# A change to a kernel

A Trainium2 kernel in Tile. Each change is traced through the code before it is run; then its result is given, and at the end why.

## The inputs

From the reference program:

~~~python
D_MODEL = 1024
BATCH = 1
SEQ = 256
DEPTH = 2
HEAD_DIM = 64
D_MIX = D_MODEL
D_FF = 2752
EPS = 1e-6
NEG_INF = -1e30
BLOCK = 128
CONV_CH = D_MODEL // 2
CONV_WIDTH = 31
SWA_Q_HEADS = (D_MIX - CONV_CH) // HEAD_DIM
SWA_KV_HEADS = 2
SWA_GROUP = SWA_Q_HEADS // SWA_KV_HEADS
SWA_WINDOW = 128
EVEN_IN = 2 * CONV_CH + (SWA_Q_HEADS + 2 * SWA_KV_HEADS) * HEAD_DIM
DIL_HEADS = 8
DIL_PAIRS = ((128, 1), (512, 4), (2048, 16))
POOL_CH = D_MIX - DIL_HEADS * HEAD_DIM
POOL_SIZES = (2, 4, 8, 16)
POOL_GROUP = POOL_CH // len(POOL_SIZES)
ODD_IN = 3 * DIL_HEADS * HEAD_DIM + POOL_CH
N_EVEN = (DEPTH + 1) // 2
N_ODD = DEPTH // 2
kernel_name = "hybrid_conv_swa_dilated_pool_macaron"
_drawn_inputs = setup_inputs
def setup_inputs(seed: int = 0) -> dict:
    key = jax.random.key(seed)
    ks = jax.random.split(key, 24)
    def nrm(k, shape, scale):
        return scale * jax.random.normal(k, shape, jnp.float32)
    return {
        "x": nrm(ks[0], (BATCH, SEQ, D_MODEL), 1.0),
        "norm_g": 1.0 + nrm(ks[1], (DEPTH, 3, D_MODEL), 0.05),
        "ffn_w_gate": nrm(ks[2], (DEPTH, 2, D_MODEL, D_FF), D_MODEL ** -0.5),
        "ffn_w_up": nrm(ks[3], (DEPTH, 2, D_MODEL, D_FF), D_MODEL ** -0.5),
        "ffn_w_down": nrm(ks[4], (DEPTH, 2, D_FF, D_MODEL), D_FF ** -0.5),
        "ev_w_in": nrm(ks[5], (N_EVEN, D_MODEL, EVEN_IN), D_MODEL ** -0.5),
        "ev_w_out": nrm(ks[6], (N_EVEN, D_MIX, D_MODEL), D_MIX ** -0.5),
        "ev_conv_w": nrm(ks[7], (N_EVEN, CONV_WIDTH, CONV_CH), CONV_WIDTH ** -0.5),
        "ev_conv_b": nrm(ks[8], (N_EVEN, CONV_CH), 0.02),
        "ev_ln_g": 1.0 + nrm(ks[9], (N_EVEN, CONV_CH), 0.05),
        "ev_ln_b": nrm(ks[10], (N_EVEN, CONV_CH), 0.02),
        "ev_q_norm_g": 1.0 + nrm(ks[11], (N_EVEN, HEAD_DIM), 0.05),
        "ev_k_norm_g": 1.0 + nrm(ks[12], (N_EVEN, HEAD_DIM), 0.05),
        "ev_sinks": nrm(ks[13], (N_EVEN, SWA_Q_HEADS), 0.5),
        "od_w_in": nrm(ks[14], (N_ODD, D_MODEL, ODD_IN), D_MODEL ** -0.5),
        "od_w_out": nrm(ks[15], (N_ODD, D_MIX, D_MODEL), D_MIX ** -0.5),
        "od_q_norm_g": 1.0 + nrm(ks[16], (N_ODD, HEAD_DIM), 0.05),
        "od_k_norm_g": 1.0 + nrm(ks[17], (N_ODD, HEAD_DIM), 0.05),
        "od_pool_w": nrm(ks[18], (N_ODD, len(POOL_SIZES), POOL_GROUP, POOL_GROUP), POOL_GROUP ** -0.5),
        "od_pool_scale": 1.0 + nrm(ks[19], (N_ODD, POOL_CH), 0.05),
    }
def setup_inputs(seed=0):
    import zlib
    import numpy as np
    out = dict(_drawn_inputs(seed))
    spreads = {}
    factors = {'ev_conv_b': 3.124,
     'ev_ln_b': 6.3,
     'ev_q_norm_g': 8.0,
     'ev_k_norm_g': 8.0,
     'ev_sinks': 28.922,
     'od_q_norm_g': 8.0,
     'od_k_norm_g': 8.0,
     'od_pool_scale': 3.209}
    for name, (base, spread) in spreads.items():
        noise = np.random.default_rng([zlib.crc32(name.encode()), seed]).standard_normal(out[name].shape)
        drawn = base * np.exp(spread * noise) if base else spread * noise
        out[name] = __import__('jax').numpy.asarray(drawn.astype(out[name].dtype))
    for name, factor in factors.items():
        out[name] = (out[name] * factor).astype(out[name].dtype)
    return out
~~~

## The kernel

This version passes the check below.

~~~python
from contextlib import ExitStack
from functools import partial
from itertools import islice
import concourse.bass as bass
import concourse.tile as tile
from concourse import mybir
from concourse._compat import with_exitstack
F32 = mybir.dt.float32
F32R = mybir.dt.float32r
I32 = mybir.dt.int32
AF = mybir.ActivationFunctionType
ALU = mybir.AluOpType
AX = mybir.AxisListType
PSUM = bass.MemoryType.PSUM
EPS = 1e-6
NEG = -1e30
LOW = -3.0e38
D = 1024
S = 256
FF = 2752
TAPS = 31
PAD = TAPS - 1
POOLS = (2, 4, 8, 16)
WB = 4
LAG = 2
CUT = 2
PRIO = 400
PADB = 16
@with_exitstack
def tile_trunk(ctx: ExitStack, tc: tile.TileContext, x, norm_g, w_gate, w_up, w_down,
               ev_in, ev_out, conv_w, conv_b, ln_g, ln_b, ev_qg, ev_kg, sinks,
               od_in, od_out, od_qg, od_kg, pool_w, pool_scale,
               c_ident, c_even, c_odd, c_band, out):
    nc = tc.nc
    const = ctx.enter_context(tc.tile_pool(name="const", bufs=1))
    raws = ctx.enter_context(tc.tile_pool(name="raws", bufs=3))
    splits = ctx.enter_context(tc.tile_pool(name="splits", bufs=WB))
    acts = ctx.enter_context(tc.tile_pool(name="acts", bufs=1))
    work = ctx.enter_context(tc.tile_pool(name="work", bufs=1))
    small = ctx.enter_context(tc.tile_pool(name="small", bufs=2))
    psum = ctx.enter_context(tc.tile_pool(name="psum", bufs=1, space=PSUM))
    def slot(name, half="h"):
        return acts.tile([128, 512], F32, name=name, tag="st" + half, bufs=12)
    def bank(name):
        return psum.tile([128, 512], F32, name=name, tag="mm", bufs=4)
    def sbank(name):
        return psum.tile([128, 512], F32, name=name, tag="sc", bufs=2)
    def tbank(name):
        return psum.tile([128, 512], F32, name=name, tag="tr", bufs=2)
    def nat(name):
        return work.tile([128, 512], F32, name=name, tag="nat", bufs=8)
    def sm(name, n):
        return small.tile([128, n], F32, name=name, tag=f"s{n}", bufs=8 if n < 8 else 3)
    ident = const.tile([128, 128], F32, name="ident")
    nc.gpsimd.dma_start(out=ident, in_=c_ident)
    vec_n = nat("vec_n")[:48, 0:128]
    nc.scalar.dma_start(out=vec_n, in_=norm_g.rearrange("l n (c p) -> (l n c) p", p=128))
    xs = [[const.tile([128, 512], F32, name=f"x{t}{d}") for d in range(2)] for t in range(2)]
    for d in range(2):
        for t in range(2):
            nc.sync.dma_start(out=xs[t][d], in_=x[0, t * 128:(t + 1) * 128, d * 512:(d + 1) * 512])
    vec_o = nat("vec_o")[:20, 0:128]
    vec_c = nat("vec_c")[:124, 0:128]
    sink_b = const.tile([128, 8], F32, name="sink_b")
    m_even = const.tile([128, 256], F32, name="m_even")
    m_odd = const.tile([128, 256], F32, name="m_odd")
    pw = const.tile([128, 4, 128], F32, name="pw")
    def columns(src, rows, name):
        ps = tbank("ps_" + name)
        nc.tensor.transpose(ps[:, :rows], src, ident[:rows, :rows])
        dst = const.tile([128, rows], F32, name=name)
        nc.vector.tensor_copy(dst, ps[:, :rows])
        return dst
    g_n = columns(vec_n, 48, "g_n")
    plan = []
    def add_unit(shape, parts):
        plan.append((shape, parts))
    def ffn_units(l, f):
        for fg in range(5):
            for w in (w_gate, w_up):
                for kh in range(2):
                    add_unit((4, 512), [(0, 128, slice(0, 512),
                             w[l, f, kh * 512:(kh + 1) * 512, fg * 512:(fg + 1) * 512])])
        for kh in range(2):
            add_unit((4, 384), [
                (0, 128, slice(192 * i, 192 * i + 192), w[l, f, kh * 512:(kh + 1) * 512, 2560:2752])
                for i, w in enumerate((w_gate, w_up))])
        for d in range(2):
            for fg in range(5):
                add_unit((4, 512), [(0, 128, slice(0, 512),
                         w_down[l, f, fg * 512:(fg + 1) * 512, d * 512:(d + 1) * 512])])
            add_unit((2, 512), [("tail", 0, slice(0, 512), w_down[l, f, 2560:2752, d * 512:(d + 1) * 512])])
    def in_units(w, cuts):
        for cut in cuts:
            for kh in range(2):
                parts, at = [], 0
                for c0, n in cut:
                    parts.append((0, 128, slice(at, at + n), w[0, kh * 512:(kh + 1) * 512, c0:c0 + n]))
                    at += n
                add_unit((4, at), parts)
    def out_units(w, permuted):
        for kh in (1, 0):
            for d in range(2):
                ws = w[0, kh * 512:(kh + 1) * 512, d * 512:(d + 1) * 512]
                if kh and permuted:
                    add_unit((4, 512), [(64 * s, 64 * s + 64, slice(0, 512), ws[s * 256:(s + 1) * 256])
                                        for s in range(2)])
                else:
                    add_unit((4, 512), [(0, 128, slice(0, 512), ws)])
    EV_CUTS = (((512, 256), (0, 256)), ((768, 256), (256, 256)), ((1024, 512),), ((1536, 256),))
    OD_CUTS = (((0, 512),), ((512, 512),), ((1024, 512),), ((1536, 512),))
    ffn_units(0, 0)
    ev0 = len(plan)
    in_units(ev_in, EV_CUTS)
    out_units(ev_out, True)
    ffn_units(0, 1)
    ffn_units(1, 0)
    od0 = len(plan)
    in_units(od_in, OD_CUTS)
    out_units(od_out, False)
    ffn_units(1, 1)
    on_pool = set(range(od0 + 10, od0 + 15))
    ready = []
    cursor = [0]
    def prepare(n):
        while len(ready) < min(n, len(plan)):
            run(unit())
    def unit():
        i = len(ready)
        steps = []
        (kc, cols), parts = plan[i]
        raw = raws.tile([128, 4, 512], F32, name="raw")
        hi = splits.tile([128, 4, 512], F32R, name="hi", tag="hi")
        lo = splits.tile([128, 4, 512], F32R, name="lo", tag="lo")
        tail = parts[0][0] == "tail"
        sub = nc.gpsimd if i in on_pool else nc.vector
        cut = 1 if i < 2 else CUT
        pieces = [(k, k + cut) for k in range(0, kc, cut)]
        if not tail:
            for k0, k1 in [(0, kc)] if i >= 2 else pieces:
                for p0, p1, cs, src in parts:
                    nc.sync.dma_start(out=raw[p0:p1, k0:k1, cs],
                                      in_=src.rearrange("(c p) n -> p c n", p=p1 - p0)[:, k0:k1])
            for k0, k1 in [(0, kc)] if i in on_pool else pieces:
                r, h, o = (w[:, k0:k1, :cols] for w in (raw, hi, lo))
                steps.append(partial(nc.scalar.activation, h, r, AF.Copy))
                steps.append(partial(sub.tensor_tensor, o, r, h.bitcast(F32), op=ALU.subtract))
        else:
            src = parts[0][3]
            nc.sync.dma_start(out=raw[:, 0], in_=src[0:128])
            for p in (0, 64):
                nc.sync.dma_start(out=raw[p:p + 64, 1], in_=src[128:192])
            steps.append(partial(nc.scalar.activation, hi[:, 0:2], raw[:, 0:2], AF.Copy))
            steps.append(partial(sub.tensor_tensor, lo[:, 0:2], raw[:, 0:2], hi[:, 0:2].bitcast(F32),
                                 op=ALU.subtract))
        ready.append((hi, lo))
        return steps
    def take():
        prepare(cursor[0] + WB)
        cursor[0] += 1
        return ready[cursor[0] - 1]
    def product(ps, lh, ll, hi, lo, cols, chunks, start, stop):
        for f in products(ps, lh, ll, hi, lo, cols, chunks, start, stop):
            f()
    def products(ps, lh, ll, hi, lo, cols, chunks, start, stop):
        seq = []
        for pn, k in chunks:
            seq += [(lh[:, k], hi[:, k, :cols])]
            if pn == 128:
                seq += [(ll[:, k], hi[:, k, :cols])]
        for pn, k in chunks:
            seq += [(lh[:pn, k], lo[:pn, k, :cols])]
        return [partial(nc.tensor.matmul, ps[:, :cols], a, b, start=start and i == 0, stop=stop and i == len(seq) - 1)
                for i, (a, b) in enumerate(seq)]
    FULL = [(128, k) for k in range(4)]
    def split_tile(*args, **kw):
        pair, steps = split_steps(*args, **kw)
        run(steps)
        return pair
    def split_steps(src, name, gain=None, tag="st", bufs=12):
        steps = []
        hi = acts.tile([128, 4, 128], F32R, name=name + "h", tag=tag + "h", bufs=bufs)
        lo = acts.tile([128, 4, 128], F32R, name=name + "l", tag=tag + "l", bufs=bufs)
        if gain is not None:
            xg = work.tile([128, 4, 128], F32, name="xg", tag="nat", bufs=8)
            steps.append(partial(nc.vector.tensor_tensor, xg, src, gain.unsqueeze(2).to_broadcast([128, 4, 128]),
                                 op=ALU.mult))
            src = xg
        steps.append(partial(nc.scalar.activation, hi, src, AF.Copy))
        steps.append(partial(nc.vector.tensor_tensor, lo, src, hi.bitcast(F32), op=ALU.subtract))
        return (hi, lo), steps
    def transposed(src, n=4, name="pt"):
        ps = tbank(name)
        for j in range(n):
            nc.tensor.transpose(ps[:, j * 128:(j + 1) * 128], src[:, j * 128:(j + 1) * 128], ident)
        return ps.rearrange("p (c q) -> p c q", c=4)
    def inv_sqrt(ss, scale, n, eng=nc.vector):
        v, a, r = sm("nv", n), sm("na", n), sm("nr", n)
        y = small.tile([128, n], I32, name="ny", tag=f"y{n}", bufs=2)
        eng.tensor_scalar(v, ss, scale, EPS, op0=ALU.mult, op1=ALU.add)
        eng.tensor_scalar(y, v.bitcast(I32), -0.5, float(0x5F3759DF), op0=ALU.mult, op1=ALU.add)
        eng.tensor_scalar(v, v, -0.5, None, op0=ALU.mult)
        cur = y.bitcast(F32)
        for i in range(3):
            eng.tensor_tensor(a, cur, cur, op=ALU.mult)
            eng.tensor_tensor(a, a, v, op=ALU.mult)
            if eng is nc.vector:
                eng.scalar_tensor_tensor(r, a, 1.5, cur, op0=ALU.add, op1=ALU.mult)
            else:
                eng.tensor_scalar(a, a, 1.5, None, op0=ALU.add)
                eng.tensor_tensor(r, cur, a, op=ALU.mult)
            cur = r
        return r
    def norm_split(n, t, d, xt):
        ts = slice(t * 128, t * 128 + 128)
        src, gain = transposed(xs[t][d]), g_n[:, n * 8 + 4 * d:n * 8 + 4 * d + 4]
        xg = work.tile([128, 4, 128], F32, name="xg", tag="nat", bufs=8)
        hi, lo = xt[:, 0, :, ts], xt[:, 1, :, ts]
        return [partial(nc.vector.tensor_tensor, xg, src, gain.unsqueeze(2).to_broadcast([128, 4, 128]), op=ALU.mult),
                partial(nc.scalar.activation, hi, xg, AF.Copy),
                partial(nc.vector.tensor_tensor, lo, xg, hi.bitcast(F32), op=ALU.subtract)]
    def norm_square(t, d, ss):
        nc.scalar.activation(nat("junk"), xs[t][d], AF.Square, accum_out=ss[:, 2 * t + d:2 * t + d + 1])
    def rstd_of(ss, eng):
        s2 = sm("s2", 2)
        sv = ss.rearrange("p (t d) -> p t d", d=2)
        eng.tensor_tensor(s2, sv[:, :, 0], sv[:, :, 1], op=ALU.add)
        r = inv_sqrt(s2, 1.0 / D, 2, eng)
        return [r[:, t:t + 1] for t in range(2)]
    class Norm:
        def __init__(self, n):
            self.n, self.ss, self.xt = n, sm("ss", 4), {}
        def steps(self, t, d):
            if d not in self.xt:
                self.xt[d] = acts.tile([128, 2, 4, S], F32R, name="xt", tag="xt", bufs=2)
            return norm_split(self.n, t, d, self.xt[d])
        def part(self, t, d):
            run(self.steps(t, d))
            norm_square(t, d, self.ss)
        def finish(self, eng=nc.gpsimd):
            self.r = rstd_of(self.ss, eng)
        def parities(self):
            ps = tbank("rT")
            for t in range(2):
                nc.tensor.transpose(ps[:, t * 128:t * 128 + 128], self.r[t].to_broadcast([128, 128]), ident)
            rp, junk = sm("rp", 2), nat("junk")
            for r in range(2):
                nc.vector.tensor_tensor(junk[:, 0:128], ps[:, r:S:2], ident, op=ALU.mult)
                nc.vector.tensor_reduce(rp[:, r:r + 1], junk[:, 0:128], axis=AX.X, op=ALU.add)
            return rp
    HALVES = [slice(t * 128, t * 128 + 128) for t in range(2)]
    PARITY = [slice(r, S, 2) for r in range(2)]
    def projects(xp, cols, tokens=HALVES):
        ps = [bank(f"pj{t}") for t in range(2)]
        def steps():
            for kh in range(2):
                hi, lo = take()
                for t in range(2):
                    h, l = (xp.xt[kh][:, i, :, tokens[t]] for i in range(2))
                    yield from products(ps[t], h, l, hi, lo, cols, FULL, kh == 0, kh == 1)
        return ps, steps()
    def project(xp, cols):
        ps, steps = projects(xp, cols)
        run(steps)
        return ps
    def run(steps, n=None):
        if isinstance(steps, list):
            for _ in range(len(steps) if n is None else min(n, len(steps))):
                steps.pop(0)()
        else:
            for f in islice(steps, n):
                f()
    def warm(func, src):
        t = sm("warm", 1)
        nc.scalar.activation(t, src, func)
    def ffn(xp, nxt, then=None):
        hts = [[None, None] for _ in range(6)]
        for fg in range(6):
            n = 512 if fg < 5 else 192
            if fg < 5:
                g = project(xp, 512)
                gs = [g[t] for t in range(2)]
            else:
                g = project(xp, 384)
                gs = [g[t][:, :192] for t in range(2)]
            sg = []
            for t in range(2):
                s = nat("sg")
                nc.scalar.activation(s[:, :n], gs[t], AF.Silu, scale=xp.r[t])
                sg.append(s)
            if fg == 5 and then is not None:
                warm(then, s[:, 0:1])
            us = project(xp, 512) if fg < 5 else [g[t][:, 192:384] for t in range(2)]
            for t in range(2):
                h = nat("h")
                nc.vector.scalar_tensor_tensor(h[:, :n], us[t] if fg == 5 else us[t][:, :], xp.r[t], sg[t][:, :n],
                                               op0=ALU.mult, op1=ALU.mult)
                if fg < 5:
                    hts[fg][t] = split_tile(transposed(h), "ht")
                else:
                    nc.vector.tensor_copy(h[:, 192:256], h[:, 128:192])
                    ps = transposed(h, 2)
                    hi = acts.tile([128, 4, 128], F32R, name="hth", tag="sth", bufs=12)
                    lo = acts.tile([128, 4, 128], F32R, name="htl", tag="stl", bufs=12)
                    nc.scalar.activation(hi[:, 0:1], ps[:, 0:1], AF.Copy)
                    nc.scalar.activation(hi[:64, 1], ps[:64, 1], AF.Copy)
                    nc.scalar.activation(lo[64:, 1], ps[64:, 1], AF.Copy)
                    nc.vector.tensor_tensor(lo[:, 0], ps[:, 0], hi[:, 0].bitcast(F32), op=ALU.subtract)
                    nc.vector.tensor_tensor(hi[64:, 1], ps[64:, 1], lo[64:, 1].bitcast(F32), op=ALU.subtract)
                    hts[fg][t] = (hi, lo)
        for d in range(2):
            ys = [bank(f"y{t}") for t in range(2)]
            for fg in range(6):
                hi, lo = take()
                chunks = FULL if fg < 5 else [(128, 0), (64, 1)]
                for t in range(2):
                    h, l = hts[fg][t]
                    product(ys[t], h, l, hi, lo, 512, chunks, fg == 0, fg == 5)
            for t in range(2):
                with tc.high_priority(offset=PRIO):
                    nc.vector.scalar_tensor_tensor(xs[t][d], ys[t], 0.5, xs[t][d], op0=ALU.mult, op1=ALU.add)
                after(nxt, t, d)
    def after(nxt, t, d):
        with tc.high_priority(offset=PRIO):
            after_(nxt, t, d)
    def after_(nxt, t, d):
        if nxt is None:
            nc.sync.dma_start(out=out[0, t * 128:(t + 1) * 128, d * 512:(d + 1) * 512], in_=xs[t][d])
        else:
            nxt.part(t, d)
            if t == 1 and d == 1:
                nxt.finish()
    def head_sums(ps, r, heads, ss, name):
        n = heads * 64
        q, sq = nat(name), nat("sq")
        nc.scalar.activation(sq[:, :n], ps[:, :n], AF.Square, scale=r)
        nc.scalar.activation(q[:, :n], ps[:, :n], AF.Copy, scale=r)
        nc.vector.tensor_reduce(ss, sq[:, :n].rearrange("p (h e) -> p h e", e=64), axis=AX.X, op=ALU.add)
        return q
    def head_norm(q, rh, heads, paired=False):
        n = heads * 64
        if not paired:
            v = q[:, :n].rearrange("p (h e) -> p h e", e=64)
            nc.vector.tensor_tensor(v, v, rh.unsqueeze(2).to_broadcast([128, heads, 64]), op=ALU.mult)
            return q
        qn = nat("qn")
        v = q.rearrange("p (s c e) -> p s c e", s=2, e=64)
        w = qn.rearrange("p (c s e) -> p s c e", s=2, e=64)
        for s in range(2):
            nc.vector.tensor_tensor(w[:, s], v[:, s], rh[:, 4 * s:4 * s + 4].unsqueeze(2).to_broadcast([128, 4, 64]),
                                    op=ALU.mult)
        return qn
    def attention(qT, vn, kchunk, vcol, mask, first, fill, last=lambda nm: None):
        nm = work.tile([128, 8, 2], F32, name="nm", tag="nm", bufs=1)
        ls = work.tile([128, 8, 2], F32, name="ls", tag="ls", bufs=1)
        os_ = [bank(f"o{t}") for t in range(2)]
        p, pT = {}, {}
        def scores(i):
            c, s = divmod(i, 2)
            pr, cq = slice(64 * s, 64 * s + 64), slice(c * 128, (c + 1) * 128)
            sc = sbank("sc")
            kk = kchunk(c)[pr]
            nc.tensor.matmul(sc[:, 0:256], qT[1][pr, cq], kk, start=True, stop=True)
            nc.tensor.matmul(sc[:, 256:384], qT[0][pr, cq], kk[:, 0:128], start=True, stop=True)
            p[i] = work.tile([128, 384], F32, name="p", tag="p", bufs=4)
            init = -LOW if first is None else first(c, s)
            for t, ks, m in ((1, slice(0, 256), mask), (0, slice(256, 384), mask[:, 128:256])):
                nc.vector.tensor_tensor_reduce(p[i][:, ks], sc[:, ks], m, -1.0, init, ALU.add, ALU.min,
                                               nm[:, i, t:t + 1])
            for t, ks in ((1, slice(0, 256)), (0, slice(256, 384))):
                nc.scalar.activation(p[i][:, ks], p[i][:, ks], AF.Exp, bias=nm[:, i, t:t + 1], scale=-1.0,
                                     accum_out=ls[:, i, t:t + 1])
        def turn(i):
            ps = tbank("pp")
            for j in range(3):
                nc.tensor.transpose(ps[:, j * 128:(j + 1) * 128], p[i][:, j * 128:(j + 1) * 128], ident)
            pT[i] = work.tile([128, 3, 128], F32, name="pT", tag="pT", bufs=3)
            nc.scalar.activation(pT[i], ps[:, 0:384].rearrange("p (c q) -> p c q", c=3), AF.Copy)
        def values(i):
            oc, vc = slice(64 * i, 64 * i + 64), vcol(*divmod(i, 2))
            nc.tensor.matmul(os_[1][:, oc], pT[i][:, 0], vn[0][:, vc], start=True, stop=False)
            nc.tensor.matmul(os_[1][:, oc], pT[i][:, 1], vn[1][:, vc], start=False, stop=True)
            nc.tensor.matmul(os_[0][:, oc], pT[i][:, 2], vn[0][:, vc], start=True, stop=True)
        for i in range(8 + LAG + 1):
            if i < 8:
                scores(i)
            if 0 <= i - LAG < 8:
                turn(i - LAG)
            if 0 <= i - LAG - 1 < 8:
                values(i - LAG - 1)
            fill(i)
            if i == 7:
                last(nm)
        return os_, nm, ls
    def attention_out(os_, ls, fill=lambda t: None):
        rl = work.tile([128, 8, 2], F32, name="rl", tag="rl", bufs=1)
        nc.vector.reciprocal(rl, ls)
        on = []
        for t in range(2):
            on.append(nat("on"))
            nc.vector.tensor_tensor(on[t].rearrange("p (h e) -> p h e", e=64),
                                    os_[t].rearrange("p (h e) -> p h e", e=64),
                                    rl[:, :, t:t + 1].to_broadcast([128, 8, 64]), op=ALU.mult)
        pts = [transposed(on[t]) for t in range(2)]
        res = []
        for t in range(2):
            fill(t)
            res.append(split_tile(pts[t], "ot"))
        return res
    def mixer_banks():
        return [[bank(f"m{t}{d}") for d in range(2)] for t in range(2)]
    def mixer_first(ys, src):
        for d in range(2):
            hi, lo = take()
            for t in range(2):
                yield from products(ys[t][d], *src[t], hi, lo, 512, FULL, True, False)
    def mixer_last(ys, src, nxt):
        units = [take() for d in range(2)]
        n = 4 // len(src[0])
        todo = []
        for j in range(len(src[0])):
            last = j == len(src[0]) - 1
            for d in range(2):
                hi, lo = units[d]
                for t in range(2):
                    h, l = src[t][j]
                    ks = slice(n * j, n * j + n)
                    product(ys[t][d], h, l, hi[:, ks], lo[:, ks], 512, FULL[:n], False, last)
                    if last:
                        run(todo, len(todo) - 1)
                        nc.vector.tensor_tensor(xs[t][d], ys[t][d], xs[t][d], op=ALU.add)
                        todo.append(partial(after, nxt, t, d))
        return todo
    def q_to_T(qn, gain, dst):
        nc.scalar.activation(dst.rearrange("p (c q) -> p c q", c=4), transposed(qn, 4, "pq"), AF.Copy, scale=gain)
    def k_to_T(kn, gain, n, dst, t):
        ps = transposed(kn, n, "pk")
        for j in range((n + 1) // 2):
            m = min(2, n)
            nc.scalar.activation(dst[j].rearrange("p (c t q) -> p c t q", c=2, t=2)[:, :m, t],
                                 ps[:, 2 * j:2 * j + m], AF.Copy, scale=gain)
    def even_mixer(xp, nxt):
        gv = project(xp, 512)
        with tc.manual_schedule(engines={mybir.EngineType.DVE, mybir.EngineType.PE}):
            todo = even_rest(xp, nxt, gv)
        run(todo)
    def even_rest(xp, nxt, gv):
        uT = [slot("uT") for _ in range(2)]
        vT = [slot("vT", "l").rearrange("p (g q) -> p g q", g=2) for _ in range(2)]
        for c in range(2):
            nc.gpsimd.memset(uT[c][:, 0:PAD], 0.0)
            nc.gpsimd.memset(vT[c][:, :, 0:PADB], 0.0)
        wT = []
        for g in range(4):
            for h in range(4):
                w = slot("wT", "hl"[h % 2]).rearrange("p (j c) -> p j c", c=64)
                nc.gpsimd.tensor_tensor(w, eye2.unsqueeze(1).to_broadcast([128, 8, 64]),
                                        taps2[:, g, 8 * h:8 * h + 8].unsqueeze(2).to_broadcast([128, 8, 64]), op=ALU.mult)
                wT.append(w)
        acc = [work.tile([128, S], F32, name=f"acc{c}", tag=f"acc{c}", bufs=1) for c in range(2)]
        def dve_tap(c, k):
            w = cw[:, k * 4 + c:k * 4 + c + 1]
            src = uT[c][:, k:k + S]
            if k:
                nc.vector.scalar_tensor_tensor(acc[c], src, w, acc[c], op0=ALU.mult, op1=ALU.add)
            else:
                nc.vector.tensor_scalar(acc[c], src, w, vo[:, c:c + 1], op0=ALU.mult, op1=ALU.add)
        def pe_conv():
            pc = sbank("pc")
            for g in range(4):
                for q in range(16):
                    w = wT[4 * g + q // 4][:, 2 * (q % 4):2 * (q % 4) + 2].rearrange("p i c -> p (i c)")
                    yield partial(nc.tensor.matmul, pc[:, g * 128:(g + 1) * 128], w,
                                  vT[g // 2][:, g % 2, q + 1:q + 129], start=q == 0, stop=q == 15)
            for g in range(4):
                yield partial(nc.scalar.activation, cv[:, g], pc[:, g * 128:(g + 1) * 128], AF.Identity,
                              bias=bias2[:, g:g + 1])
        cv = work.tile([128, 4, 128], F32, name="cv", tag="cv", bufs=1)
        taps = [partial(dve_tap, c, k) for k in range(TAPS) for c in range(2)]
        conv = pe_conv()
        def gated(ps, r, dst):
            sg = nat("sg")
            nc.scalar.activation(sg[:, :256], ps[:, 0:256], AF.Sigmoid, scale=r)
            v = [w.rearrange("p (g c) -> p g c", c=64) for w in (ps[:, 256:], sg[:, :256])]
            nc.vector.scalar_tensor_tensor(dst, v[0], r, v[1], op0=ALU.mult, op1=ALU.mult)
        rp = xp.parities()
        u = [nat("u") for t in range(2)]
        for t in range(2):
            gated(gv[t], xp.r[t], u[t][:, :256].rearrange("p (g c) -> p g c", c=64))
        gv, steps = projects(xp, 512, PARITY)
        for t in range(2):
            run(steps, 9)
            pt = transposed(u[t], 2)
            for c in range(2):
                nc.scalar.activation(uT[c][:, PAD + t * 128:PAD + (t + 1) * 128], pt[:, c], AF.Copy)
        run(steps, 6)
        run(taps, 6)
        run(steps)
        run(taps, 8)
        u2 = nat("u2").rearrange("p (g r c) -> p g r c", g=4, r=2)
        for t in range(2):
            gated(gv[t], rp[:, t:t + 1], u2[:, :, t])
        qps, steps = projects(xp, 512)
        run(steps, 12)
        pt = transposed(u2.rearrange("p g r c -> p (g r c)"))
        for j in range(2):
            nc.scalar.activation(vT[j][:, :, PADB:PADB + 128], pt[:, 2 * j:2 * j + 2], AF.Copy)
        run(steps, 12)
        run(taps, 7)
        run(steps)
        run(taps, 6)
        hs = work.tile([128, 20], F32, name="hs", tag="hs", bufs=1)
        qns = [head_sums(qps[t], xp.r[t], 8, hs[:, 8 * t:8 * t + 8], "q") for t in range(2)]
        run(taps, 4)
        kps = project(xp, 256)
        run(taps, 3)
        kns = [head_sums(kps[t], xp.r[t], 2, hs[:, 16 + 2 * t:18 + 2 * t], "k") for t in range(2)]
        rh = inv_sqrt(hs, 1.0 / 64, 20)
        run(conv, 20)
        vn = []
        kT = work.tile([128, 512], F32, name="kT0", tag="kT0", bufs=1)
        qT = [slot("qT", "l") for t in range(2)]
        kns = [head_norm(kns[t], rh[:, 16 + 2 * t:18 + 2 * t], 2) for t in range(2)]
        qns = [head_norm(qns[t], rh[:, 8 * t:8 * t + 8], 8, paired=True) for t in range(2)]
        for t in range(2):
            k_to_T(kns[t], vo[:, 17:18], 1, [kT], t)
        for t in range(2):
            q_to_T(qns[t], gq_e, qT[t])
        for t in range(2):
            v = work.tile([128, 512], F32, name="vn", tag="vn", bufs=2)
            nc.scalar.activation(v[:, :128], kps[t][:, 128:256], AF.Copy, scale=xp.r[t])
            vn.append(v)
        run(conv, 8)
        run(taps, 4)
        def fill(i):
            run(taps, 3)
            run(conv, 6 if i < 3 else 3)
        es = work.tile([128, 8, 2], F32, name="es", tag="es", bufs=1)
        def sink_terms(nm):
            nc.vector.tensor_tensor(es.rearrange("p (c s) t -> p c s t", s=2),
                                    sink_b.rearrange("p (s c) -> p c s", s=2).unsqueeze(3).to_broadcast([128, 4, 2, 2]),
                                    nm.rearrange("p (c s) t -> p c s t", s=2), op=ALU.add)
        os_, nm, ls = attention(qT, vn, lambda c: kT[:, 0:256], lambda c, s: slice(64 * s, 64 * s + 64), m_even,
                                lambda c, s: sink_n[:, 4 * s + c:4 * s + c + 1], fill, sink_terms)
        nc.scalar.activation(es, es, AF.Exp)
        warm(AF.Silu, es[:, 0, 0:1])
        nc.vector.tensor_tensor(ls, ls, es, op=ALU.add)
        run(taps)
        run(conv)
        cps = [sbank("cn") for j in range(2)]
        for r in range(2):
            for c in range(2):
                nc.tensor.transpose(cps[0][:, r * 256 + c * 128:r * 256 + (c + 1) * 128], acc[c][:, PARITY[r]], ident)
        back = cps[1].rearrange("p (i g c) -> p g i c", i=2, g=4)
        for g in range(4):
            nc.tensor.transpose(back[:, g], cv[:, g], ident)
        of = [[cps[0][:, r * 256:(r + 1) * 256], cps[1][:, (1 - r) * 256:(2 - r) * 256]] for r in range(2)]
        o = attention_out(os_, ls)
        st, mv = sm("st", 24), sm("mv", 4)
        for r in range(2):
            for j in range(2):
                nc.vector.bn_stats(st[:, 12 * r + 6 * j:12 * r + 6 * j + 6], of[r][j])
            nc.vector.bn_aggr(mv[:, 2 * r:2 * r + 2], st[:, 12 * r:12 * r + 12])
        r_ = inv_sqrt(mv.rearrange("p (t m) -> p t m", m=2)[:, :, 1], 1.0, 2)
        ys = mixer_banks()
        steps = mixer_first(ys, o)
        run(steps, 20)
        yn = [nat("yn") for r in range(2)]
        for j in range(2):
            for r in range(2):
                nc.vector.tensor_scalar(yn[r][:, j * 256:(j + 1) * 256], of[r][j], mv[:, 2 * r:2 * r + 1], r_[:, r:r + 1],
                                        op0=ALU.subtract, op1=ALU.mult)
        us = [[], []]
        for j in range(2):
            run(steps, 6)
            ps = tbank("yt")
            for c in range(2):
                for r in range(2):
                    nc.tensor.transpose(ps[:, c * 256 + r * 128:c * 256 + r * 128 + 128],
                                        yn[r][:, (2 * j + c) * 128:(2 * j + c + 1) * 128], ident)
            ua = work.tile([128, 2, S], F32, name="ua", tag="nat", bufs=8)
            for c in range(2):
                k = 2 * j + c
                nc.scalar.activation(ua[:, c].rearrange("p (b r) -> p r b", r=2),
                                     ps[:, c * 256:(c + 1) * 256].rearrange("p (r b) -> p r b", r=2),
                                     AF.Silu, scale=vo[:, 4 + k:5 + k], bias=vo[:, 8 + k:9 + k])
            hi, lo = (acts.tile([128, 2, S], F32R, name="ut" + n, tag="st" + n, bufs=12) for n in "hl")
            nc.scalar.activation(hi, ua, AF.Copy)
            nc.vector.tensor_tensor(lo, ua, hi.bitcast(F32), op=ALU.subtract)
            for t in range(2):
                us[t].append([w[:, :, HALVES[t]] for w in (hi, lo)])
        run(steps)
        return mixer_last(ys, us, nxt)
    def odd_mixer(xp, nxt):
        qT, kT = [slot("qT") for t in range(2)], [slot("kT", "l") for j in range(2)]
        band = [slot("band", "hl"[gi % 2])[:, 0:384] for gi in range(4)]
        for gi in range(4):
            nc.gpsimd.dma_start(out=band[gi], in_=c_band[:, gi])
        qk = []
        for name in "qk":
            ps = project(xp, 512)
            ss = work.tile([128, 16], F32, name="hs" + name, tag="hs" + name, bufs=1)
            ns = [head_sums(ps[t], xp.r[t], 8, ss[:, 8 * t:8 * t + 8], name) for t in range(2)]
            rh = inv_sqrt(ss, 1.0 / 64, 16, nc.gpsimd)
            qk.append([head_norm(ns[t], rh[:, 8 * t:8 * t + 8], 8) for t in range(2)])
        for t in range(2):
            q_to_T(qk[0][t], gq_o, qT[t])
        for t in range(2):
            k_to_T(qk[1][t], vo[:, 19:20], 4, kT, t)
        vps = project(xp, 512)
        vn = []
        for t in range(2):
            v = work.tile([128, 512], F32, name="vn", tag="vn", bufs=2)
            nc.scalar.activation(v, vps[t], AF.Copy, scale=xp.r[t])
            vn.append(v)
        ups, steps = projects(xp, 512)
        os_, nm, ls = attention(qT, vn, lambda c: kT[c // 2][:, (c % 2) * 256:(c % 2) * 256 + 256],
                                lambda c, s: slice((2 * c + s) * 64, (2 * c + s) * 64 + 64), m_odd, None,
                                lambda i: run(steps, 6))
        run(steps)
        un = []
        for t in range(2):
            u = nat("un")
            nc.scalar.activation(u, ups[t], AF.Copy, scale=xp.r[t])
            un.append(u)
        us = [[acts.tile([128, 4, 128], F32R, name=f"pu{t}{i}", tag="sth" if i == 0 else "stl", bufs=12)
               for i in range(2)] for t in range(2)]
        for gi in range(4):
            gs = slice(gi * 128, (gi + 1) * 128)
            ps = sbank("pp")
            nc.tensor.matmul(ps[:, 0:256], un[0][:, gs], band[gi][:, 0:256], start=True, stop=False)
            nc.tensor.matmul(ps[:, 128:256], un[1][:, gs], band[gi][:, 256:384], start=False, stop=True)
            pl = work.tile([128, 256], F32, name="pl", tag="pl", bufs=2)
            nc.scalar.activation(pl, ps[:, 0:256], AF.Copy)
            p2 = sbank("p2")
            nc.tensor.matmul(p2[:, 0:256], pw[:, gi], pl, start=True, stop=True)
            sc = vo[:, 12 + gi:13 + gi]
            for t in range(2):
                h, l = us[t]
                src = p2[:, t * 128:(t + 1) * 128]
                nc.scalar.activation(h[:, gi], src, AF.Copy, scale=sc)
                nc.vector.scalar_tensor_tensor(l[:, gi], src, sc, h[:, gi].bitcast(F32), op0=ALU.mult,
                                               op1=ALU.subtract)
        o = attention_out(os_, ls)
        ys = mixer_banks()
        run(mixer_first(ys, us))
        run(mixer_last(ys, [[p] for p in o], nxt))
    n0 = Norm(0)
    with tc.manual_schedule(engines={mybir.EngineType.DVE, mybir.EngineType.Activation}):
        warm(AF.Silu, ident[:, 0:1])
        units = [unit(), unit()]
        xp = [n0.steps(t, 0) for t in range(2)]
        for i in range(3):
            run(xp[0], 1)
            run(xp[1], 1)
        run(units[0], 4)
        xp = [n0.steps(t, 1) for t in range(2)]
        for t in range(2):
            run(xp[t], 1)
            run(units[0], 2)
        for i in range(2):
            for t in range(2):
                run(xp[t], 1)
        run(units[1])
        for d in range(2):
            for t in range(2):
                norm_square(t, d, n0.ss)
        n0.finish(nc.vector)
    q = nc.gpsimd
    for i, v in enumerate((conv_b, ln_g, ln_b, pool_scale)):
        q.dma_start(out=vec_o[4 * i:4 * i + 4, :], in_=v[0].rearrange("(c p) -> c p", p=128))
    for i, v in enumerate((ev_qg, ev_kg, od_qg, od_kg)):
        for h in range(2):
            q.dma_start(out=vec_o[16 + i:17 + i, h * 64:(h + 1) * 64], in_=v)
    q.dma_start(out=vec_c, in_=conv_w[0].rearrange("k (c p) -> (k c) p", p=128))
    q.dma_start(out=sink_b, in_=sinks.to_broadcast([128, 8]))
    nc.sync.dma_start(out=m_even, in_=c_even)
    nc.sync.dma_start(out=m_odd, in_=c_odd)
    nc.sync.dma_start(out=pw, in_=pool_w[0].rearrange("g i o -> i g o"))
    vo = columns(vec_o, 20, "vo")
    cw = columns(vec_c, 124, "cw")
    sink_n = const.tile([128, 8], F32, name="sink_n")
    nc.vector.tensor_scalar(sink_n, sink_b, -1.0, None, op0=ALU.mult)
    gq_e = const.tile([128, 1], F32, name="gq_e")
    gq_o = const.tile([128, 1], F32, name="gq_o")
    nc.vector.tensor_scalar(gq_e, vo[:, 16:17], 0.125, None, op0=ALU.mult)
    nc.vector.tensor_scalar(gq_o, vo[:, 18:19], 0.125, None, op0=ALU.mult)
    eye2 = const.tile([128, 64], F32, name="eye2")
    nc.vector.tensor_tensor(eye2, ident[:, 0:64], ident[:, 64:128], op=ALU.add)
    taps2 = const.tile([128, 4, 32], F32, name="taps2")
    bias2 = const.tile([128, 4], F32, name="bias2")
    nc.vector.memset(taps2, 0.0)
    for g in range(4):
        rows, c = slice(g % 2 * 64, g % 2 * 64 + 64), 2 + g // 2
        for r in range(2):
            to = slice(r * 64, r * 64 + 64)
            nc.vector.tensor_copy(taps2[to, g, 1 - r:32 - r], cw[rows].rearrange("p (k c) -> p k c", c=4)[:, :, c])
            nc.vector.tensor_copy(bias2[to, g:g + 1], vo[rows, c:c + 1])
    phases = [(0, partial(ffn, then=AF.Sigmoid)), (1, even_mixer), (2, ffn), (3, partial(ffn, then=AF.Exp)), (4, odd_mixer),
              (5, ffn)]
    cur = n0
    for n, f in phases:
        nxt = Norm(n + 1) if n < 5 else None
        f(cur, nxt)
        cur = nxt
def _constants():
    import numpy as np
    qi = np.arange(128)[:, None]
    kj = np.arange(256)[None, :]
    dist = qi + 128 - kj
    even = np.where((dist >= 0) & (dist <= 127), 0.0, NEG).astype(np.float32)
    count = (((dist >= 0) & (dist <= 128)).astype(np.int64) + ((dist >= 0) & (dist % 4 == 0))
             + ((dist >= 0) & (dist % 16 == 0)))
    odd = np.where(count > 0, np.log(np.maximum(count, 1)), NEG).astype(np.float32)
    band = np.zeros((128, 4, 384), np.float32)
    s = np.arange(128)[:, None]
    for i, w in enumerate(POOLS):
        t = np.arange(256)[None, :]
        d = t - s
        b = np.where((d >= 0) & (d < w), 1.0 / np.minimum(t + 1, w), 0.0) - (d == 0)
        band[:, i, :256] = b
        d = np.arange(128)[None, :] - s
        band[:, i, 256:] = np.where((d >= 0) & (d < w), 1.0 / w, 0.0) - (d == 0)
    return {"ident": np.eye(128, dtype=np.float32), "even": even, "odd": odd, "band": band}
_INS = ["x", "norm_g", "ffn_w_gate", "ffn_w_up", "ffn_w_down", "ev_w_in", "ev_w_out", "ev_conv_w", "ev_conv_b",
        "ev_ln_g", "ev_ln_b", "ev_q_norm_g", "ev_k_norm_g", "ev_sinks", "od_w_in", "od_w_out", "od_q_norm_g",
        "od_k_norm_g", "od_pool_w", "od_pool_scale"]
_OUTS = [((1, 256, 1024), "float32")]
def kernel(**inputs):
    import numpy as _np
    import concourse.bacc as _bacc
    import concourse.tile as _tile
    from concourse import mybir as _mybir
    from concourse.bass_utils import run_bass_kernel_spmd as _run
    nc = _bacc.Bacc("TRN2", target_bir_lowering=False, num_devices=1)
    arrays, args = {}, []
    given = [(name, inputs[name]) for name in _INS] + list(_constants().items())
    for name, a in given:
        a = _np.ascontiguousarray(a)
        arrays[f"in_{name}_dram"] = a
        args.append(nc.dram_tensor(f"in_{name}_dram", a.shape, _mybir.dt.from_np(a.dtype), kind="ExternalInput").ap())
    for i, (shape, dtype) in enumerate(_OUTS):
        dt = _mybir.dt.from_np(_np.dtype(dtype))
        args.append(nc.dram_tensor(f"out_{i}_dram", shape, dt, kind="ExternalOutput").ap())
    with _tile.TileContext(nc, schedule_with_timeline_sim=True) as tc:
        tile_trunk(tc, *args)
    r = _run(nc, [arrays], core_ids=[0])
    got = tuple(r.results[0][f"out_{i}_dram"] for i in range(len(_OUTS)))
    return got[0]
~~~

## The check

Each version is built for the chip and then run in the instruction-level simulator with its race detector on. The run must end, and the outputs must be finite and agree with the reference within bounds. A version can fail by a data race, a semaphore race, a deadlock, NaN or inf, wrong values, a read of memory that it has not written, or a refusal by the build. The simulator fills memory that was never written with NaN and refuses most reads of bytes that still belong to an earlier tile. Tile gives a tile its slot at its first write; tiles of one tag take their slots in the order in which the code first writes them, while other ready work may be reordered; a deadlock over slots is found when the kernel is built.

## Change 1, to the kernel above

~~~diff
--- before.py
+++ after.py
@@ -107,7 +107,7 @@
                                         for s in range(2)])
                 else:
                     add_unit((4, 512), [(0, 128, slice(0, 512), ws)])
-    EV_CUTS = (((512, 256), (0, 256)), ((768, 256), (256, 256)), ((1024, 512),), ((1536, 256),))
+    EV_CUTS = (((512, 256), (0, 256)), ((1024, 512),), ((1536, 256),), ((768, 256), (256, 256)))
     OD_CUTS = (((0, 512),), ((512, 512),), ((1024, 512),), ((1536, 512),))
     ffn_units(0, 0)
     ev0 = len(plan)
@@ -155,8 +155,8 @@
                                  op=ALU.subtract))
         ready.append((hi, lo))
         return steps
-    def take():
-        prepare(cursor[0] + WB)
+    def take(ahead=WB):
+        prepare(cursor[0] + ahead)
         cursor[0] += 1
         return ready[cursor[0] - 1]
     def product(ps, lh, ll, hi, lo, cols, chunks, start, stop):
@@ -329,7 +329,7 @@
         else:
             nxt.part(t, d)
             if t == 1 and d == 1:
-                nxt.finish()
+                nxt.finish(nc.vector if nxt.n == 1 else nc.gpsimd)
     def head_sums(ps, r, heads, ss, name):
         n = heads * 64
         q, sq = nat(name), nat("sq")
@@ -392,7 +392,7 @@
             if i == 7:
                 last(nm)
         return os_, nm, ls
-    def attention_out(os_, ls, fill=lambda t: None):
+    def attention_out(os_, ls, fill=lambda t: None, first=lambda: None):
         rl = work.tile([128, 8, 2], F32, name="rl", tag="rl", bufs=1)
         nc.vector.reciprocal(rl, ls)
         on = []
@@ -401,6 +401,7 @@
             nc.vector.tensor_tensor(on[t].rearrange("p (h e) -> p h e", e=64),
                                     os_[t].rearrange("p (h e) -> p h e", e=64),
                                     rl[:, :, t:t + 1].to_broadcast([128, 8, 64]), op=ALU.mult)
+        first()
         pts = [transposed(on[t]) for t in range(2)]
         res = []
         for t in range(2):
@@ -415,21 +416,18 @@
             for t in range(2):
                 yield from products(ys[t][d], *src[t], hi, lo, 512, FULL, True, False)
     def mixer_last(ys, src, nxt):
-        units = [take() for d in range(2)]
         n = 4 // len(src[0])
         todo = []
-        for j in range(len(src[0])):
-            last = j == len(src[0]) - 1
-            for d in range(2):
-                hi, lo = units[d]
-                for t in range(2):
-                    h, l = src[t][j]
+        for d in range(2):
+            hi, lo = take(WB - 1)
+            for t in range(2):
+                for j, (h, l) in enumerate(src[t]):
                     ks = slice(n * j, n * j + n)
-                    product(ys[t][d], h, l, hi[:, ks], lo[:, ks], 512, FULL[:n], False, last)
-                    if last:
-                        run(todo, len(todo) - 1)
-                        nc.vector.tensor_tensor(xs[t][d], ys[t][d], xs[t][d], op=ALU.add)
-                        todo.append(partial(after, nxt, t, d))
+                    product(ys[t][d], h, l, hi[:, ks], lo[:, ks], 512, FULL[:n], False, j == len(src[t]) - 1)
+                run(todo)
+                nc.vector.tensor_tensor(xs[t][d], ys[t][d], xs[t][d], op=ALU.add)
+                todo.append(partial(after, nxt, t, d))
+            prepare(cursor[0] + WB - 1)
         return todo
     def q_to_T(qn, gain, dst):
         nc.scalar.activation(dst.rearrange("p (c q) -> p c q", c=4), transposed(qn, 4, "pq"), AF.Copy, scale=gain)
@@ -466,7 +464,7 @@
             else:
                 nc.vector.tensor_scalar(acc[c], src, w, vo[:, c:c + 1], op0=ALU.mult, op1=ALU.add)
         def pe_conv():
-            pc = sbank("pc")
+            pc = bank("pc")
             for g in range(4):
                 for q in range(16):
                     w = wT[4 * g + q // 4][:, 2 * (q % 4):2 * (q % 4) + 2].rearrange("p i c -> p (i c)")
@@ -483,58 +481,59 @@
             nc.scalar.activation(sg[:, :256], ps[:, 0:256], AF.Sigmoid, scale=r)
             v = [w.rearrange("p (g c) -> p g c", c=64) for w in (ps[:, 256:], sg[:, :256])]
             nc.vector.scalar_tensor_tensor(dst, v[0], r, v[1], op0=ALU.mult, op1=ALU.mult)
-        rp = xp.parities()
         u = [nat("u") for t in range(2)]
         for t in range(2):
             gated(gv[t], xp.r[t], u[t][:, :256].rearrange("p (g c) -> p g c", c=64))
-        gv, steps = projects(xp, 512, PARITY)
+        qps, steps = projects(xp, 512)
         for t in range(2):
             run(steps, 9)
             pt = transposed(u[t], 2)
             for c in range(2):
                 nc.scalar.activation(uT[c][:, PAD + t * 128:PAD + (t + 1) * 128], pt[:, c], AF.Copy)
         run(steps, 6)
-        run(taps, 6)
-        run(steps)
-        run(taps, 8)
-        u2 = nat("u2").rearrange("p (g r c) -> p g r c", g=4, r=2)
-        for t in range(2):
-            gated(gv[t], rp[:, t:t + 1], u2[:, :, t])
-        qps, steps = projects(xp, 512)
-        run(steps, 12)
-        pt = transposed(u2.rearrange("p g r c -> p (g r c)"))
-        for j in range(2):
-            nc.scalar.activation(vT[j][:, :, PADB:PADB + 128], pt[:, 2 * j:2 * j + 2], AF.Copy)
-        run(steps, 12)
-        run(taps, 7)
+        run(taps, 4)
         run(steps)
         run(taps, 6)
         hs = work.tile([128, 20], F32, name="hs", tag="hs", bufs=1)
+        kps, steps = projects(xp, 256)
+        run(steps, 24)
         qns = [head_sums(qps[t], xp.r[t], 8, hs[:, 8 * t:8 * t + 8], "q") for t in range(2)]
-        run(taps, 4)
-        kps = project(xp, 256)
-        run(taps, 3)
+        run(steps)
+        run(taps, 2)
+        gv, steps = projects(xp, 512, PARITY)
+        run(steps, 8)
         kns = [head_sums(kps[t], xp.r[t], 2, hs[:, 16 + 2 * t:18 + 2 * t], "k") for t in range(2)]
+        vn = []
+        for t in range(2):
+            v = work.tile([128, 512], F32, name="vn", tag="vn", bufs=2)
+            nc.scalar.activation(v[:, :128], kps[t][:, 128:256], AF.Copy, scale=xp.r[t])
+            vn.append(v)
         rh = inv_sqrt(hs, 1.0 / 64, 20)
-        run(conv, 20)
-        vn = []
         kT = work.tile([128, 512], F32, name="kT0", tag="kT0", bufs=1)
         qT = [slot("qT", "l") for t in range(2)]
         kns = [head_norm(kns[t], rh[:, 16 + 2 * t:18 + 2 * t], 2) for t in range(2)]
         qns = [head_norm(qns[t], rh[:, 8 * t:8 * t + 8], 8, paired=True) for t in range(2)]
+        run(steps, 16)
+        rp = xp.parities()
+        run(taps, 6)
+        run(steps, 12)
         for t in range(2):
             k_to_T(kns[t], vo[:, 17:18], 1, [kT], t)
         for t in range(2):
             q_to_T(qns[t], gq_e, qT[t])
-        for t in range(2):
-            v = work.tile([128, 512], F32, name="vn", tag="vn", bufs=2)
-            nc.scalar.activation(v[:, :128], kps[t][:, 128:256], AF.Copy, scale=xp.r[t])
-            vn.append(v)
-        run(conv, 8)
-        run(taps, 4)
+        run(steps)
+        u2 = nat("u2").rearrange("p (g r c) -> p g r c", g=4, r=2)
         def fill(i):
-            run(taps, 3)
-            run(conv, 6 if i < 3 else 3)
+            if i == 0:
+                for r in range(2):
+                    gated(gv[r], rp[:, r:r + 1], u2[:, :, r])
+            elif i == 2:
+                pt = transposed(u2.rearrange("p g r c -> p (g r c)"))
+                for j in range(2):
+                    nc.scalar.activation(vT[j][:, :, PADB:PADB + 128], pt[:, 2 * j:2 * j + 2], AF.Copy)
+            elif i < 10:
+                run(conv, 6)
+            run(taps, 5)
         es = work.tile([128, 8, 2], F32, name="es", tag="es", bufs=1)
         def sink_terms(nm):
             nc.vector.tensor_tensor(es.rearrange("p (c s) t -> p c s t", s=2),
@@ -545,8 +544,11 @@
         nc.scalar.activation(es, es, AF.Exp)
         warm(AF.Silu, es[:, 0, 0:1])
         nc.vector.tensor_tensor(ls, ls, es, op=ALU.add)
+        o = attention_out(os_, ls, first=lambda: run(conv))
         run(taps)
-        run(conv)
+        ys = mixer_banks()
+        steps = mixer_first(ys, o)
+        run(steps, 4)
         cps = [sbank("cn") for j in range(2)]
         for r in range(2):
             for c in range(2):
@@ -555,24 +557,20 @@
         for g in range(4):
             nc.tensor.transpose(back[:, g], cv[:, g], ident)
         of = [[cps[0][:, r * 256:(r + 1) * 256], cps[1][:, (1 - r) * 256:(2 - r) * 256]] for r in range(2)]
-        o = attention_out(os_, ls)
         st, mv = sm("st", 24), sm("mv", 4)
         for r in range(2):
             for j in range(2):
                 nc.vector.bn_stats(st[:, 12 * r + 6 * j:12 * r + 6 * j + 6], of[r][j])
             nc.vector.bn_aggr(mv[:, 2 * r:2 * r + 2], st[:, 12 * r:12 * r + 12])
         r_ = inv_sqrt(mv.rearrange("p (t m) -> p t m", m=2)[:, :, 1], 1.0, 2)
-        ys = mixer_banks()
-        steps = mixer_first(ys, o)
-        run(steps, 20)
         yn = [nat("yn") for r in range(2)]
         for j in range(2):
             for r in range(2):
                 nc.vector.tensor_scalar(yn[r][:, j * 256:(j + 1) * 256], of[r][j], mv[:, 2 * r:2 * r + 1], r_[:, r:r + 1],
                                         op0=ALU.subtract, op1=ALU.mult)
+        run(steps, 28)
         us = [[], []]
         for j in range(2):
-            run(steps, 6)
             ps = tbank("yt")
             for c in range(2):
                 for r in range(2):
@@ -589,6 +587,7 @@
             nc.vector.tensor_tensor(lo, ua, hi.bitcast(F32), op=ALU.subtract)
             for t in range(2):
                 us[t].append([w[:, :, HALVES[t]] for w in (hi, lo)])
+            run(steps, 6)
         run(steps)
         return mixer_last(ys, us, nxt)
     def odd_mixer(xp, nxt):
~~~

### Trace

1. The hunks, in order.
 - `EV_CUTS`: the first cut stays, then q `(1024,512)`, k/v `(1536,256)`, and the second gated cut last.
 - `take(ahead=WB)`: a parameter for how far `hi`/`lo` units are prepared ahead.
 - `after_`: `nxt.finish` runs on `nc.vector` for norm 1.
 - `attention_out`: a `first` callback placed between the `on` multiplies and the transposes.
 - `mixer_last`: d is now the outer loop, with `take(WB - 1)` and a `prepare` after each d.
 - `pe_conv`: `pc` moves from tag "sc" (2 banks) to tag "mm" (4 banks).
 - `even_rest`: the projections become q, k/v, then the parity gated one. The gating of `u2`, the write of `vT` and all of `conv` move into `fill` and later.
 - The tail: `attention_out` with `run(conv)`, `mixer_banks` and the first `mixer_first` steps now come before the `cn` banks.

2. Do the units still match their consumers? Plan order is gated A (512), q (512), k/v (256), gated B (512), two units each. Consumption is `project(xp, 512)`, `qps` with 512, `kps` with 256, `gv` with 512 and `PARITY`. These agree, and the k/v unit holds k in columns 0:128 and v in 128:256, as `kps[t][:, 128:256]` expects.

3. `mixer_last` and `take(WB - 1)`: at cursor c the previous plain `take` prepared up to c-1+4 = c+3 units, so `prepare(c+3)` adds nothing. After the products of unit c, the cursor is c+1 and `prepare(c+4)` builds unit c+3. With 4 slots that one needs the slot of unit c-1, whose matmuls have been issued already. The second d prepares unit c+4, which needs the slot of unit c, also issued before. No cycle arises between DVE and PE here. Chunks run j = 0, 1 with `ks` 0:2 and 2:4, and stop falls on the last j, so each sum is complete before the add into `xs`.

4. `finish(nc.vector)`: `rstd_of` and `inv_sqrt` take the engine. The vector branch uses `scalar_tensor_tensor` on small SBUF tiles, the same branch that the opening norm uses. The operands are legal.

5. Banks of tag "mm". First gated `gv` takes 2 and `qps` takes 2. `kps` needs the first two, whose readers `gated(gv[t], ...)` stand earlier. Parity `gv` needs the two of `qps`, whose readers `head_sums(qps[t], ...)` stand before its first matmul. `kps` is released by `head_sums` and the `vn` copies. `gv` is released by `gated` in `fill(0)`. Next come `pc` and the two `o` banks, three of four. `mixer_banks` then wants four: `run(steps, 4)` touches only `ys[0][0]`, the free fourth bank. Later ones wait for `on`, which reads `os_`, and for the four ACT reads of `pc` issued by `run(conv)`; all precede them. No bank deadlock shows.

6. Who writes what `conv` reads, and when? The operand is `vT[g // 2][:, g % 2, q + 1:q + 129]`. `vT` has 256 columns per g. `nc.gpsimd.memset(vT[c][:, :, 0:PADB], 0.0)` writes columns 0 to 15. Columns 16 to 143 are written only by the activation into `vT[j][:, :, PADB:PADB + 128]`. That activation now sits in `fill` under `elif i == 2`.

7. `fill` run by hand. `attention` calls `fill(i)` for i = 0 to 10.
 - i = 0: `gated` writes `u2` for r = 0 and 1; then 5 taps.
 - i = 1: not 0, not 2, and 1 < 10, so `run(conv, 6)` is taken.
 - i = 2: the transposes of `u2` and the write of `vT`.
 - i = 3 to 9: `run(conv, 6)` each time.
 - i = 10: taps only.
 Is there an earlier write of `vT` outside `fill`? The old one, before the attention, is removed by the diff, and the memset covers only the pad.

8. The i = 1 trip in numbers. The generator starts there, since `run(conv, 20)` and `run(conv, 8)` are both gone. It emits g = 0, q = 0 to 5. The q = 0 matmul reads `vT[0][:, 0, 1:129]`; columns 1 to 15 are zeros, columns 16 to 128 have no writer yet. The q = 5 matmul reads columns 6 to 133, again mostly unwritten. Can scheduling move the write ahead of these reads? Dependencies follow the order in which accesses are traced, so the i = 2 activation is a later write that must wait for the reads. PE is also held to program order by `manual_schedule`. The read therefore comes first on every schedule.

9. What lies in those bytes? `vT` is `slot("vT", "l")`, tag "stl" with 12 slots, which the first FFN's `lo` tiles filled. The memset gives `vT` its slot, and columns 16 onward still hold an earlier tile's bytes. That read is refused before any wrong number reaches the output.

10. Remaining places. `u2` takes a "nat" slot only at `fill(0)`, when `u`, `q` and `k` have had their readers. `rp` is formed by `xp.parities()` before `fill(0)`. The dilution of taps is harmless: 4+6+2+6 plus 5 at each of 11 trips exceeds 62. `cv` is written by `run(conv)` in `first` before `back` is transposed. Nothing here fails earlier.

11. Weighing: the banks, unit order and callbacks close. The certain fault is the `run(conv, 6)` at i = 1, which reads `vT` columns 16 onward before the i = 2 write. The forecast is a refused read of bytes the tile has not written; NaN reaching the output is the less likely face of the same fault.

Verdict before the run: it reads memory that it has not written, or goes out of bounds (chance of passing: 4 in 100).

### Result

The version read memory that it had not written, or went out of bounds.

~~~text
RuntimeError: Attempt to read data for sbuf tensor vT_1650 (id: 229) accessed memory that's potentially conflicting with
  - htl_403 (line 183, id: 70)
~~~

## Trying a fix

Steps 8 and 9 found this fault: vT_1650 is the `slot("vT", "l")` tile read by the matmuls of `run(conv, 6)` at i = 1, and htl_403 is an earlier tile of tag "stl". A repair must start `conv` after the i = 2 write.

~~~diff
--- before.py
+++ after.py
@@ -532,5 +532,5 @@
                 for j in range(2):
                     nc.scalar.activation(vT[j][:, :, PADB:PADB + 128], pt[:, 2 * j:2 * j + 2], AF.Copy)
-            elif i < 10:
+            elif 2 < i < 10:
                 run(conv, 6)
             run(taps, 5)
~~~

Trips 3 to 9 now emit 42 of the 68 steps of `conv`, all after `vT` columns 16 to 143 are written; `run(conv)` in `first` emits the other 26 before `cv` is transposed. `pc` now takes its bank after both `o` tiles, with parity `gv` already read, so three of four banks are held. The remaining risk is a second fault in the reordered tail that the refused read hid. Chance of passing: 88 in 100.

The patched version passed the check.

The run confirms that starting `conv` after the `vT` write closes the fault, and that the reordered tail hid no second fault in the simulator; the patched version was not run on a chip. The patch cures the fault. It gives up the `conv` work of trip 1, leaving 26 steps instead of 20 to `first`. A repair need not wait for trip 2: moving the `vT` write to `elif i == 1`, ahead of the first `run(conv, 6)`, is another place, untested. No other hunk was tested alone.

## Why change 1 failed

The rule comes from the check's description and the message: most reads of tile bytes that nothing has written are refused while they still belong to an earlier tile. In the passing kernel the activation into `vT` stood ahead of `run(conv, 20)`, so Tile ordered the read after the write.

A chip would be harmed (not run): six matmuls of group 0 would accumulate stale `htl` values into `pc`, since Tile makes a later write wait for an earlier traced read.

The trace in hindsight. The forecast was right, by the true cause. Steps 7 and 8 decided it, and they hold. Recounted: the trips are i = 0 to 10; the taps give 18 plus 55, against 62; `conv` has 64 matmuls and 4 activations; the "stl" tag has 12 slots and the first FFN fills 12 `lo` tiles. The message confirms step 9. Step 8 leans on `manual_schedule` for the order of PE, whose semantics are not printed; the traced order of accesses suffices without it.

To carry over. When work is moved into a per-trip callback with `if`/`elif` branches, list the branch taken on every trip and check that the bytes of a tile are written, in an earlier trip or earlier in the same one, before the first read of them.
